# Feed-forward second matmul: last hidden chunk partly moved to the seven-product scheme, fixed PSUM banks, and residual transposes staged through DRAM

A Trainium2 kernel in Tile, reviewed for correctness before it was run.

## The reference

~~~python
import jax, jax.numpy as jnp
from jax import lax
import numpy as np
D_MODEL = 2048
BATCH = 1
SEQ = 512
DEPTH = 1
D_MIX = D_MODEL
D_CONV = D_MIX // 2
CONV_WIDTH = 3
N_HEADS = 8
HEAD_DIM = 128
D_ATTN = N_HEADS * HEAD_DIM
N_KV_HEADS = 2
GQA_GROUP = N_HEADS // N_KV_HEADS
D_KV = N_KV_HEADS * HEAD_DIM
N_BRANCH = 3
CMP_LEN = 32
CMP_STRIDE = 16
CMP_HIDDEN = 256
SLC_LEN = 64
N_SLC = 16
WINDOW = 512
Q_BLOCK = 128
ROPE_THETA = 10000.0
D_FF = 4 * D_MODEL
EPS = 1e-6
FORCE_BONUS = 1e4
D_IN = 3 * D_CONV + D_ATTN + 2 * N_BRANCH * D_KV + N_BRANCH * N_HEADS
kernel_name = "hybrid_shortconv_nsa_adaln_block"
def rms_norm(x, g):
    xf = x.astype(jnp.float32)
    y = xf * lax.rsqrt(jnp.mean(xf * xf, axis=-1, keepdims=True) + EPS)
    return (y * g.astype(jnp.float32)).astype(x.dtype)
def modulate(h, shift, scale):
    return h * (1 + scale[:, None, :]) + shift[:, None, :]
def rope_tables(seq):
    inv = ROPE_THETA ** (-jnp.arange(0, HEAD_DIM, 2, dtype=jnp.float32) / HEAD_DIM)
    ang = jnp.arange(seq, dtype=jnp.float32)[:, None] * inv[None, :]
    return jnp.cos(ang), jnp.sin(ang)
def apply_rope(x, cos, sin):
    xf = x.astype(jnp.float32)
    x1, x2 = jnp.split(xf, 2, axis=-1)
    c = cos[:, None, :]
    s = sin[:, None, :]
    return jnp.concatenate([x1 * c - x2 * s, x2 * c + x1 * s], axis=-1).astype(x.dtype)
def masked_softmax(s, mask):
    s = jnp.where(mask, s, jnp.finfo(jnp.float32).min)
    p = jax.nn.softmax(s, axis=-1)
    return jnp.where(mask, p, 0.0)
def split_points():
    sizes = [D_CONV, D_CONV, D_CONV, D_ATTN] + [D_KV] * (2 * N_BRANCH) + [N_BRANCH * N_HEADS]
    return [int(v) for v in np.cumsum(sizes)[:-1]]
def short_conv_mixer(u_b, u_c, u_h, conv_w, conv_b):
    v = u_c * u_h
    S = v.shape[1]
    vp = jnp.pad(v, ((0, 0), (CONV_WIDTH - 1, 0), (0, 0)))
    z = conv_b + sum(conv_w[k] * vp[:, k:k + S] for k in range(CONV_WIDTH))
    return u_b * z
def compress(kv, pe, w1, w2):
    S = kv.shape[2]
    n_cmp = (S - CMP_LEN) // CMP_STRIDE + 1
    idx = jnp.arange(n_cmp)[:, None] * CMP_STRIDE + jnp.arange(CMP_LEN)[None, :]
    blocks = kv[:, :, idx, :] + pe
    flat = blocks.reshape(blocks.shape[:3] + (CMP_LEN * HEAD_DIM,))
    return jax.nn.gelu(flat @ w1) @ w2
def nsa_attention(q, k_cmp, v_cmp, k_slc, v_slc, k_win, v_win, gates):
    B, _, S, _ = q.shape
    n_cmp = k_cmp.shape[2]
    n_slc = S // SLC_LEN
    top = min(N_SLC, n_slc)
    n_qb = S // Q_BLOCK
    scale = HEAD_DIM ** -0.5
    cmp_end = jnp.arange(n_cmp) * CMP_STRIDE + CMP_LEN - 1
    ci = jnp.arange(n_cmp)[:, None]
    sj = jnp.arange(n_slc)[None, :]
    cmp_to_slc = ((ci * CMP_STRIDE <= sj * SLC_LEN + SLC_LEN - 1)
                  & (ci * CMP_STRIDE + CMP_LEN - 1 >= sj * SLC_LEN)).astype(jnp.float32)
    k_blocks = k_slc.reshape(B, N_KV_HEADS, n_slc, SLC_LEN, HEAD_DIM)
    v_blocks = v_slc.reshape(B, N_KV_HEADS, n_slc, SLC_LEN, HEAD_DIM)
    pad = ((0, 0), (0, 0), (WINDOW, 0), (0, 0))
    k_wp = jnp.pad(k_win, pad)
    v_wp = jnp.pad(v_win, pad)
    bi = jnp.arange(B)[:, None, None, None]
    gi = jnp.arange(N_KV_HEADS)[None, :, None, None]
    blk_ids = jnp.arange(n_slc)[None, :]
    in_blk = jnp.arange(SLC_LEN)
    def one_block(qb):
        qs = qb * Q_BLOCK
        t = qs + jnp.arange(Q_BLOCK)
        qbk = lax.dynamic_slice_in_dim(q, qs, Q_BLOCK, axis=2).reshape(
            B, N_KV_HEADS, GQA_GROUP, Q_BLOCK, HEAD_DIM)
        s = jnp.einsum('bgrqd,bgnd->bgrqn', qbk, k_cmp).astype(jnp.float32) * scale
        p_cmp = masked_softmax(s, cmp_end[None, :] <= t[:, None])
        o_cmp = jnp.einsum('bgrqn,bgnd->bgrqd', p_cmp.astype(v_cmp.dtype), v_cmp)
        imp = jnp.einsum('bgrqn,nj->bgqj', p_cmp, cmp_to_slc)
        cur = (t // SLC_LEN)[:, None]
        valid = blk_ids * SLC_LEN <= t[:, None]
        forced = (blk_ids == 0) | (blk_ids == cur) | (blk_ids == cur - 1)
        score = jnp.where(valid, imp + jnp.where(forced, FORCE_BONUS, 0.0), -1.0)
        _, sel = lax.top_k(score, top)
        k_sel = k_blocks[bi, gi, sel].reshape(B, N_KV_HEADS, Q_BLOCK, top * SLC_LEN, HEAD_DIM)
        v_sel = v_blocks[bi, gi, sel].reshape(B, N_KV_HEADS, Q_BLOCK, top * SLC_LEN, HEAD_DIM)
        pos = (sel[..., None] * SLC_LEN + in_blk).reshape(B, N_KV_HEADS, Q_BLOCK, top * SLC_LEN)
        s = jnp.einsum('bgrqd,bgqkd->bgrqk', qbk, k_sel).astype(jnp.float32) * scale
        p = masked_softmax(s, (pos <= t[:, None])[:, :, None])
        o_slc = jnp.einsum('bgrqk,bgqkd->bgrqd', p.astype(v_sel.dtype), v_sel)
        kw = lax.dynamic_slice_in_dim(k_wp, qs, WINDOW + Q_BLOCK, axis=2)
        vw = lax.dynamic_slice_in_dim(v_wp, qs, WINDOW + Q_BLOCK, axis=2)
        kpos = (qs - WINDOW + jnp.arange(WINDOW + Q_BLOCK))[None, :]
        wmask = (kpos >= 0) & (kpos <= t[:, None]) & (kpos > t[:, None] - WINDOW)
        s = jnp.einsum('bgrqd,bgkd->bgrqk', qbk, kw).astype(jnp.float32) * scale
        p = masked_softmax(s, wmask)
        o_win = jnp.einsum('bgrqk,bgkd->bgrqd', p.astype(vw.dtype), vw)
        g = lax.dynamic_slice_in_dim(gates, qs, Q_BLOCK, axis=1).reshape(
            B, Q_BLOCK, N_KV_HEADS, GQA_GROUP, N_BRANCH).transpose(0, 2, 3, 1, 4)
        return g[..., 0:1] * o_cmp + g[..., 1:2] * o_slc + g[..., 2:3] * o_win
    out = lax.map(one_block, jnp.arange(n_qb))
    return out.transpose(1, 0, 4, 2, 3, 5).reshape(B, S, D_ATTN)
def setup_inputs(seed: int = 0) -> dict:
    key = jax.random.key(seed)
    ks = jax.random.split(key, 24)
    f32 = jnp.float32
    def nrm(k, shape, s):
        return jax.random.normal(k, shape, f32) * s
    L = DEPTH
    return {
        "x": nrm(ks[0], (BATCH, SEQ, D_MODEL), 1.0),
        "c": nrm(ks[1], (BATCH, D_MODEL), 1.0),
        "w_ada": nrm(ks[2], (L, D_MODEL, 6 * D_MODEL), 0.5 * D_MODEL ** -0.5),
        "b_ada": nrm(ks[3], (L, 6 * D_MODEL), 0.02),
        "norm1_g": 1.0 + nrm(ks[4], (L, D_MODEL), 0.02),
        "w_in": nrm(ks[5], (L, D_MODEL, D_IN), D_MODEL ** -0.5),
        "conv_w": nrm(ks[6], (L, CONV_WIDTH, D_CONV), CONV_WIDTH ** -0.5),
        "conv_b": nrm(ks[7], (L, D_CONV), 0.02),
        "cmp_pe_k": nrm(ks[8], (L, CMP_LEN, HEAD_DIM), 0.1),
        "cmp_pe_v": nrm(ks[9], (L, CMP_LEN, HEAD_DIM), 0.1),
        "cmp_w1_k": nrm(ks[10], (L, CMP_LEN * HEAD_DIM, CMP_HIDDEN), (CMP_LEN * HEAD_DIM) ** -0.5),
        "cmp_w2_k": nrm(ks[11], (L, CMP_HIDDEN, HEAD_DIM), CMP_HIDDEN ** -0.5),
        "cmp_w1_v": nrm(ks[12], (L, CMP_LEN * HEAD_DIM, CMP_HIDDEN), (CMP_LEN * HEAD_DIM) ** -0.5),
        "cmp_w2_v": nrm(ks[13], (L, CMP_HIDDEN, HEAD_DIM), CMP_HIDDEN ** -0.5),
        "gnorm_conv_g": 1.0 + nrm(ks[14], (L, D_CONV), 0.02),
        "gnorm_attn_g": 1.0 + nrm(ks[15], (L, D_ATTN), 0.02),
        "w_out": nrm(ks[16], (L, D_MIX, D_MODEL), D_MIX ** -0.5),
        "norm2_g": 1.0 + nrm(ks[17], (L, D_MODEL), 0.02),
        "w_ff1": nrm(ks[18], (L, D_MODEL, D_FF), D_MODEL ** -0.5),
        "w_ff2": nrm(ks[19], (L, D_FF, D_MODEL), D_FF ** -0.5),
        "normf_g": 1.0 + nrm(ks[20], (D_MODEL,), 0.02),
    }
def reference(x, c, w_ada, b_ada, norm1_g, w_in, conv_w, conv_b, cmp_pe_k, cmp_pe_v,
              cmp_w1_k, cmp_w2_k, cmp_w1_v, cmp_w2_v, gnorm_conv_g, gnorm_attn_g,
              w_out, norm2_g, w_ff1, w_ff2, normf_g):
    B, S, _ = x.shape
    cos, sin = rope_tables(S)
    mod_all = jnp.einsum('bd,ldm->lbm', jax.nn.silu(c), w_ada) + b_ada[:, None, :]
    cuts = split_points()
    def kv_heads(t, rope):
        t = t.reshape(B, S, N_KV_HEADS, HEAD_DIM)
        if rope:
            t = apply_rope(t, cos, sin)
        return t.transpose(0, 2, 1, 3)
    for l in range(DEPTH):
        sh1, sc1, g1, sh2, sc2, g2 = jnp.split(mod_all[l], 6, axis=-1)
        h = modulate(rms_norm(x, norm1_g[l]), sh1, sc1)
        u = h @ w_in[l]
        u_b, u_c, u_h, q, kc, vc, ksl, vsl, kwn, vwn, gl = jnp.split(u, cuts, axis=-1)
        y_conv = short_conv_mixer(u_b, u_c, u_h, conv_w[l], conv_b[l])
        q = apply_rope(q.reshape(B, S, N_HEADS, HEAD_DIM), cos, sin).transpose(0, 2, 1, 3)
        k_cmp = compress(kv_heads(kc, True), cmp_pe_k[l], cmp_w1_k[l], cmp_w2_k[l])
        v_cmp = compress(kv_heads(vc, False), cmp_pe_v[l], cmp_w1_v[l], cmp_w2_v[l])
        gates = jax.nn.sigmoid(gl.astype(jnp.float32)).astype(x.dtype).reshape(
            B, S, N_HEADS, N_BRANCH)
        y_attn = nsa_attention(q, k_cmp, v_cmp, kv_heads(ksl, True), kv_heads(vsl, False),
                               kv_heads(kwn, True), kv_heads(vwn, False), gates)
        mixed = jnp.concatenate([rms_norm(y_conv, gnorm_conv_g[l]),
                                 rms_norm(y_attn, gnorm_attn_g[l])], axis=-1)
        x = x + g1[:, None, :] * (mixed @ w_out[l])
        h = modulate(rms_norm(x, norm2_g[l]), sh2, sc2)
        x = x + g2[:, None, :] * (jnp.square(jax.nn.relu(h @ w_ff1[l])) @ w_ff2[l])
    return rms_norm(x, normf_g)
_drawn_inputs = setup_inputs
def setup_inputs(seed=0):
    import zlib
    import numpy as np
    out = dict(_drawn_inputs(seed))
    spreads = {}
    factors = {'norm1_g': 7.133,
     'conv_b': 191.53,
     'cmp_pe_k': 8.0,
     'cmp_pe_v': 13.234,
     'gnorm_conv_g': 112.316,
     'gnorm_attn_g': 109.901,
     'norm2_g': 18.091,
     'normf_g': 24.011}
    for name, (base, spread) in spreads.items():
        noise = np.random.default_rng([zlib.crc32(name.encode()), seed]).standard_normal(out[name].shape)
        drawn = base * np.exp(spread * noise) if base else spread * noise
        out[name] = __import__('jax').numpy.asarray(drawn.astype(out[name].dtype))
    for name, factor in factors.items():
        out[name] = (out[name] * factor).astype(out[name].dtype)
    return out
~~~

## The kernel before

This version passed the check below.

Parts that the change does not touch are left out, as marked.

~~~python
import math
from itertools import cycle
from contextlib import ExitStack
import concourse.bass as bass
import concourse.tile as tile
from concourse import mybir
from concourse._compat import with_exitstack
F32 = mybir.dt.float32
F32R = mybir.dt.float32r
BF16 = mybir.dt.bfloat16
AF = mybir.ActivationFunctionType
OP = mybir.AluOpType
AX = mybir.AxisListType
P = 128
T = 512
D = 2048
NK = D // P
HD = 128
NG = 2
NR = 4
NQ = T // P
NCMP = (T - 32) // 16 + 1
EPS = 1e-6
NEG = -1e30
SCALE = HD ** -0.5
BLOB = 1072
SLOT = 1024
NMAIN = 29
NSIDE = 7
NWA = 8
NBANK = 6
NLATE = 14
NATT = 3
NGATE = 6
NWARM = 3
SLACK = 4.0
MARGIN = 6.0
FAST = 378e3
V_BADA, V_N1, V_CW, V_CB, V_GC, V_GA, V_N2, V_C, V_ID, V_END = \
    0, 96, 112, 136, 144, 152, 160, 176, 192, 320
C_COS, C_SIN, C_MASK, C_CMASK, C_ROW, C_END = 0, 512, 1024, 1152, 1280, 1281
M_SH1, M_SC1, M_G1, M_SH2, M_SC2, M_G2 = range(6)
W_A, W_F, W_V, W_T = 64, 128, 134, 256
# ... lines 44 to 51 left out
class Order:
    RATE = 340e3
# ... lines 54 to 161 left out
    def emit(self):
# ... lines 163 to 181 left out
        for _, i in sorted(best[1]):
            ins = self.tc.keep_in_program_order(nodes[i].call())
            if nodes[i].born:
                if prev is not None:
                    self.tc.add_manual_dep(
# ... lines 187 to 277 left out
def hybrid_layer(ctx: ExitStack, tc: tile.TileContext, a, out):
    nc = tc.nc
    PSUM = bass.MemoryType.PSUM
    consts = ctx.enter_context(tc.tile_pool(name="consts", bufs=1))
    small = ctx.enter_context(tc.tile_pool(name="small", bufs=4))
    mainp = ctx.enter_context(tc.tile_pool(name="mainp", bufs=NMAIN))
    dram = ctx.enter_context(tc.tile_pool(name="dram", bufs=1, space=bass.MemoryType.DRAM))
    front = ExitStack()
    attc = front.enter_context(tc.tile_pool(name="attc", bufs=1))
    stage = front.enter_context(tc.tile_pool(name="stage", bufs=2))
    def slot(dtype=F32, name="m"):
        return mainp.tile([P, SLOT], dtype, name=name, tag="m")
# ... lines 290 to 295 left out
    ts = [small.tile([P, T], F32, name="t", tag="t", bufs=5) for _ in range(5)]
    scr, temps = ts[0].bitcast(BF16), cycle(ts[1:])
    accums = cycle([small.tile([P, T], F32, name="sacc", tag="acc2k", bufs=2) for _ in range(2)])
    wraw = cycle([stage.tile([P, BLOB + 16], F32, name="raw", bufs=3) for _ in range(3)])
    whl = cycle([[stage.tile([P, BLOB + 16], F32R, name=n) for n in ("wh", "wl")] for _ in range(2)])
    accs = cycle([small.tile([P, 2], F32, name="acc") for _ in range(4)])
    def temp(shape=(P, T), dtype=F32, name=None):
        t = next(temps)[:, :math.prod(shape[1:])].bitcast(dtype)
        if len(shape) == 4:
# ... lines 305 to 320 left out
    def weights(src, cols=1024, spare=False):
# ... lines 322 to 327 left out
        return wh, wl
    def split(dst, src):
        nc.scalar.activation(dst[:, 0], src, AF.Copy)
        nc.vector.tensor_tensor(out=dst[:, 1], in0=src, in1=dst[:, 0].bitcast(F32), op=OP.subtract)
# ... lines 332 to 341 left out
    vec = consts.tile([P, V_END], F32, name="vec")
# ... lines 343 to 350 left out
    attc_cst = attc.tile([P, 320], F32, name="cst")
# ... lines 352 to 357 left out
    ones = consts.tile([P, P], F32, name="ones")
    nc.vector.memset(ones, 1.0)
    eps = consts.tile([P, 1], F32, name="eps")
    nc.vector.memset(eps, EPS)
    mod = consts.tile([P, 96], F32, name="mod")
    aff = consts.tile([P, 2 * NK], F32, name="aff")
    cs = [pair(name="cs") for _ in range(2)]
    sc = small.tile([P, NK], F32, name="sc", bufs=1)
# ... lines 366 to 370 left out
    nc.scalar.activation(small.tile([P, 1], F32, name="junk", bufs=1), th[:, 0:1], AF.Sqrt, scale=0.0, bias=eps)
# ... lines 372 to 391 left out
    def col(which, k):
        return mod[:, which * NK + k:which * NK + k + 1]
    def row_norm(bank, square, width, dst, t0=0, t1=NQ):
        total = bank()
        for t in range(t0, t1):
# ... lines 397 to 399 left out
    def row_bcast(bank, total, width, dst):
        n = total.shape[-1]
        rs = small.tile([P, NQ], F32, name="rs", bufs=3)[:, :n]
# ... lines 403 to 423 left out
    side = proj.enter_context(tc.tile_pool(name="side", bufs=NSIDE, reuse_waits="tile"))
    psp = proj.enter_context(tc.tile_pool(name="psp", bufs=8, space=PSUM))
    banks = cycle([psp.tile([P, T], F32, name="ps") for _ in range(8)])
# ... lines 427 to 458 left out
    csd = [dram.tile([P, 2, T], F32, name=f"csd{i}") for i in range(2)]
# ... lines 460 to 465 left out
    def tokens(k, r):
        x = xs[k // 2][:, k % 2]
        if k < 3:
            nc.vector.scalar_tensor_tensor(out=x, in0=r, scalar=aff[:, k:k + 1], in1=x, op0=OP.mult, op1=OP.mult)
            h = side.tile([P, 2, T], F32R, name="h")
# ... lines 471 to 473 left out
        h = side.tile([P, 2, T], F32R, name="h") if k < NSIDE else pair(F32R, name="h_m")
# ... lines 475 to 507 left out
    kslc = [attc.tile([P, 2, 32 + T], F32R, name=f"kslc{g}") for g in range(NG)]
# ... lines 509 to 549 left out
    nc.scalar.activation(small.tile([P, 1], F32, name="junk", bufs=1), eps, AF.Tanh)
# ... lines 551 to 664 left out
    vcmp = attc.tile([P, NG, 2, P], F32R, name="vcmp")
# ... lines 666 to 668 left out
    attc.tile([P, 56], F32, name="fill")
# ... lines 670 to 775 left out
    gates = attc.tile([P, NQ, NG, NR, 3], F32, name="gates")
# ... lines 777 to 786 left out
    def values(g):
        pv = [both[i] for i in (4, 6, 7, 5)] if g else [bank() for _ in range(NQ)]
        for n, blk in enumerate(range(4) if g == 0 else (2, 3, 1, 0)):
            wh, wl = weights(a["w_v"][g * 4 + blk], BLOB)
            more_ada(1)
            tick()
            for j in range(4):
                k = blk * 4 + j
                s = slice(j * 268, (j + 1) * 268)
                for t in range(NQ):
                    c = slice(t * P, (t + 1) * P)
                    mm3(pv[t][:, :268], hs[k][:, 0, c], hs[k][:, 1, c], wh[:, s], wl[:, s],
                        n + j == 0, (n, j) == (3, 3), m=W_V)
            if g == 0 and blk == 1:
                with floating():
                    row_norm(other, sacc, 1024, rc)
                    nc.scalar.activation(small.tile([P, 1], F32, name="junk", bufs=1), rc[:, 0:1], AF.Tanh)
        vr = slot(name="vr")[:, :1024].rearrange("p (t c) -> p t c", t=NQ) if g else None
        for t in range(NQ):
            if g == 0:
                hold(g, t, pv[t])
            else:
                nc.scalar.activation(vr[:, t], pv[t][:, :256], AF.Copy)
            nc.scalar.activation(gate(g, t), pv[t][:, 256:268], AF.Tanh, scale=0.5)
            if g == 0:
# ... lines 812 to 820 left out
    def mixed(j):
# ... lines 822 to 824 left out
        m = pair(F32R, name="mix")
        split(m, y)
        mix.append(m)
    def heads(g):
# ... lines 829 to 837 left out
    def queries(g):
# ... lines 839 to 847 left out
        for n in range(NR):
            if n % 2 == 0:
                rp = pair(name="qr")
            raws.append(rp[:, n % 2])
            nc.scalar.activation(raws[-1], pq[n], AF.Copy)
    values(0)
    queries(0)
# ... lines 855 to 871 left out
    pa = att.enter_context(tc.tile_pool(name="pa", bufs=8, reuse_waits="tile"))
    pss = att.enter_context(tc.tile_pool(name="pss", bufs=3, space=PSUM, reuse_waits="tile"))
    psw = att.enter_context(tc.tile_pool(name="psw", bufs=2, space=PSUM, reuse_waits="tile"))
    psv = att.enter_context(tc.tile_pool(name="psv", bufs=1, space=PSUM, reuse_waits="tile"))
    pst = att.enter_context(tc.tile_pool(name="pst", bufs=2, space=PSUM, reuse_waits="tile"))
    ssq = attc.tile([P, NG, NQ], F32, name="ssq")
    x1 = []
    nc = tc.nc
    temps = cycle(ts)
    nc = order = Order(tc, mix[0].tensor.tag, NMAIN, passes=6)
    order.waits = True
    order.column = 0.000453
    order.table = 1
    pws = cycle([psw.tile([P, T], F32, name="pw") for _ in range(2)])
    scores = cycle([pss.tile([P, T], F32, name="s") for _ in range(3)])
    turned = cycle([pst.tile([P, T], F32, name="pt") for _ in range(2)])
    pvs = cycle([psv.tile([P, T], F32, name="pv")])
    ps_ = cycle([pa.tile([P, T], F32, name="p") for _ in range(8)])
    tts = cycle([pa.tile([P, 2, T], F32R, name="tt", bufs=3) for _ in range(3)])
    pcs = cycle([attc.tile([P, NR + 3, 32], F32, name="pc", bufs=2) for _ in range(2)])
    srs = cycle([attc.tile([P, P], F32, name="sr")])
    cols4 = {n: cycle([small.tile([P, NR], F32, name=n) for _ in range(4)]) for n in ("nm", "sm", "cf")}
    def out_conv(m):
        if m % 4 < 2:
            x1.append(slot(name="x1")[:, :1024].rearrange("p (c j t) -> p c j t", c=2, j=2))
            order.keep(x1[-1])
            for j in range(2):
                nc.sync.dma_start(out=x1[-1][:, :, j],
                                  in_=a["xr"][m // 4 * 2 + j, :, m % 2].rearrange("p (c t) -> p c t", c=2))
        ps = next(pws)
        wh, wl = oc.pop() if oc else weights(a["w_oc"][m])
# ... lines 903 to 909 left out
    def attention(g, qb):
        L = (qb + 1) * P
# ... lines 912 to 916 left out
        for b in (1, 2):
# ... lines 918 to 940 left out
            for r in range(NR):
                p = probs[b, r]
                if b == 2:
                    nc.scalar.activation(p[:, :L], p[:, :L], AF.Copy, scale=cf[:, r:r + 1])
                else:
                    nc.vector.tensor_scalar(p[:, :L], p[:, :L], cf[:, r:r + 1], None, op0=OP.mult)
# ... lines 947 to 972 left out
        def turn_over(src):
            pt = next(turned)
            for r, x in enumerate(src):
                nc.tensor.transpose(pt[:, r * P:(r + 1) * P], x, ident)
            if len(src) == 1:
                t = temp(name="own")
                nc.vector.tensor_tensor(out=t.rearrange("p (r n) -> p r n", r=NR),
                                        in0=pt[:, None, :P].to_broadcast([P, NR, P]),
                                        in1=own[:, :, None].to_broadcast([P, NR, P]), op=OP.mult)
                pt = t
            tt = next(tts)
            split(tt, pt)
            return tt
        tt = turn_over(jobs[0][0])
        for n, (_, v) in enumerate(jobs):
            ahead_tt = turn_over(jobs[n + 1][0]) if n + 1 < len(jobs) else None
            mm3_low(by_block(pv, "p (r i b) -> p r i b"), v[:, 0], v[:, 1], by_block(tt[:, 0]), by_block(tt[:, 1]),
                    n == 0, n + 1 == len(jobs))
            tt = ahead_tt
        sq = temp(name="sq")
        nc.scalar.activation(sq, pv, AF.Square)
        for r in range(NR):
            nc.scalar.activation(ya[g * NR + r][:, qc], pv[:, r * P:(r + 1) * P], AF.Copy)
        sr = next(srs)
        nc.vector.tensor_reduce(out=sr, in_=sq.rearrange("p (r t) -> p t r", r=NR), axis=AX.X, op=OP.add)
# ... lines 998 to 1004 left out
    for g in range(NG):
# ... lines 1006 to 1009 left out
        if g:
            for t in range(NQ):
                hold(g, t, vr[:, t])
                open_gate(g, t)
        for qb in range(NQ):
            attention(g, qb)
            for _ in range(1 + (g and qb < 3)):
                out_conv(m)
                m += 1
    tot = small.tile([P, NQ], F32, name="tot", bufs=1)
# ... lines 1020 to 1023 left out
    for j in range(8):
# ... lines 1025 to 1028 left out
        order.keep(mt)
        split(mt, y)
        mixa.append(mt)
    while m < NK:
        out_conv(m)
        m += 1
    late_ada(NATT, 4, nc.gpsimd)
    oa = [weights(a["w_oa"][k]) for k in range(2)]
    order.emit()
# ... lines 1038 to 1043 left out
    ffp = ffn.enter_context(tc.tile_pool(name="ffp", bufs=2, reuse_waits="tile"))
    psf = ffn.enter_context(tc.tile_pool(name="psf", bufs=8, space=PSUM, reuse_waits="tile"))
    HT = T // 2
    rw = cycle([ffp.tile([P, 1024], F32, name="rw", bufs=6) for _ in range(6)])
    ffp.tile([P, 48], F32, name="skip", bufs=1)
    gt = cycle([ffp.tile([P, 2, 2, HT], F32R, name="gt", bufs=3) for _ in range(3)])
    raw12 = cycle([ffp.tile([P, 1024], F32, name="gt", bufs=3) for _ in range(3)])
    gb = cycle([ffp.tile([P, 2, HT], F32R, name="gb", bufs=1)])
    p1s = cycle([ffp.tile([P, HT], F32, name="p1", bufs=3) for _ in range(3)])
    sg = {t: cycle([ffp.tile([P, 1024], d, name="sg", bufs=2) for _ in range(2)])
          for t, d in (("first", F32R), ("sums", F32))}
    hl = cycle([ffp.tile([P, n], F32R, name=f"hl{n}", bufs=b) for n, b in ((2176, 2), (2128, 1))
                for _ in range(b)])
    banks = cycle([psf.tile([P, T], F32, name="pf") for _ in range(8)])
    LO, HI = slice(0, HT), slice(HT, T)
    halves = (LO, HI)
    whole = slice(0, T)
    def bankf():
        return next(banks)
    def raw_blob(src):
        raw = next(rw)
        nc.sync.dma_start(out=raw, in_=src)
        return raw
    def hl_tile(lo=0):
# ... lines 1068 to 1074 left out
    def hilo(dst, src, minus=False):
        if len(dst[0].shape) == 3:
            src = src.rearrange("p (a b) -> p a b", a=2)
        if minus:
            nc.scalar.activation(dst[0], src, AF.Copy, scale=-1.0)
            nc.vector.scalar_tensor_tensor(out=dst[1], in0=src, scalar=-1.0, in1=dst[0].bitcast(F32),
                                           op0=OP.mult, op1=OP.subtract)
        else:
            nc.scalar.activation(dst[0], src, AF.Copy)
            nc.vector.tensor_tensor(out=dst[1], in0=src, in1=dst[0].bitcast(F32), op=OP.subtract)
        return dst
    def square_into(sacc, xm, c, first):
# ... lines 1087 to 1090 left out
        else:
            sq = temp(name="sq")[:, c]
            nc.scalar.activation(like(sq), xm, AF.Square)
            nc.vector.tensor_tensor(out=sacc[:, c], in0=sacc[:, c], in1=sq, op=OP.add)
    def residual(ps, m, c):
# ... lines 1096 to 1102 left out
        square_into(sacc, xm, c, m == 0)
    late_ada(len(behind), 4, nc.sync)
    x1d = [dram.tile([P, 2, 2, HT], F32, name=f"x1d{i}") for i in range(NK // 2)]
    sacc = accum()
    pm = [bankf() for _ in range(8)]
    for k in range(8):
        wh, wl = oa[k] if k < 2 else hilo(hl_tile(16), raw_blob(a["w_oa"][k]))
# ... lines 1110 to 1112 left out
    for i in range(8):
        residual(pm[i][:, whole], i, whole)
        if i % 4 > 1:
            j = i // 4 * 2 + i % 2
            nc.gpsimd.dma_start(out=x1d[j], in_=x1[j])
    kept = []
    for i in range(8):
# ... lines 1120 to 1123 left out
        elif i == 4:
            dst = [next(gt).rearrange("p a b c -> p (a b c)")
                   for _ in range(2)]
        else:
            dst = [slot(F32R, name="kw")[:, :1024] for _ in range(2)]
        kept.append(hilo(dst, raw_blob(a["w_oa2"][i])))
    def late_out(hf):
        ps = []
        for i in range(8):
            if i % 2 == 0:
                ps.append(bankf())
            wh, wl = kept[i]
            for k in range(8):
                mm3(ps[-1][:, halves[i % 2]], columns(wh, k), columns(wl, k), mixa[k][:, 0, halves[hf]],
                    mixa[k][:, 1, halves[hf]], k == 0, k == 7, m=W_F)
        for i in range(8):
            c = halves[hf]
            residual(ps[i // 2][:, halves[i % 2]], 8 + i, c)
            if i % 4 > 1:
                j = 4 + i // 4 * 2 + i % 2
                nc.gpsimd.dma_start(out=x1d[j][:, hf], in_=x1[j][:, hf])
    B1, U6, T5, B2, T7, B3, T4, G12 = range(8)
    r2 = accum("rc")
    tok = [[None] * 4 for _ in range(7)]
    def tslot():
        return slot(F32R, name="tk")[:, :4 * HT].rearrange("p (k h t) -> p k h t", k=2, h=2)
    def tsplit(dst, src):
        nc.scalar.activation(dst[:, :, 0], src, AF.Copy)
        nc.vector.tensor_tensor(out=dst[:, :, 1], in0=src, in1=dst[:, :, 0].bitcast(F32), op=OP.subtract)
    def sub(dst, x, y, op=OP.subtract):
        nc.vector.tensor_tensor(out=dst, in0=x, in1=y, op=op)
    def normed(i, hf):
        c = halves[hf]
        x = x1[i][:, hf]
        t = temp((P, 2, HT), name="xr")
        nc.vector.tensor_tensor(out=t, in0=x, in1=r2[:, None, c].to_broadcast([P, 2, HT]), op=OP.mult)
        for j in range(2):
            k = i // 2 * 4 + i % 2 + 2 * j
            nc.scalar.activation(x[:, j], t[:, j], AF.Identity, scale=aff[:, NK + k:NK + k + 1],
                                 bias=col(M_SH2, k))
    def half_norm(hf, dst):
        with floating():
            row_norm(bankf, sacc, D, dst, 2 * hf, 2 * hf + 2)
    def low_tokens():
        for i in range(8):
            normed(i, 0)
            b = (B1, B2)[i % 2]
            tok[b][i // 2] = tslot()
            tsplit(tok[b][i // 2], x1[i][:, 0])
    def high_tokens():
        for q in range(4):
            tok[T5][q], tok[B3][q] = tslot(), tslot()
            t5 = temp((P, 2, HT), name="t5")
            for u in range(2):
                normed(2 * q + u, 1)
            sub(t5, x1[2 * q][:, 1], x1[2 * q][:, 0])
            tsplit(tok[B3][q], x1[2 * q + 1][:, 1])
            tsplit(tok[T5][q], t5)
        for q in range(4):
            t7, u6, t4 = [temp((P, 2, HT), name="t") for _ in range(3)]
            x, y = x1[2 * q], x1[2 * q + 1]
            sub(t7, x[:, 1], y[:, 1])
            sub(u6, x[:, 0], t7)
            sub(t4, y[:, 0], u6)
            for i, t in ((T7, t7), (U6, u6), (T4, t4)):
                tok[i][q] = tslot()
                tsplit(tok[i][q], t)
    def plus(dst, x, src):
        if src is None:
            sub(dst, dst, x, OP.add)
        else:
            nc.gpsimd.dma_start(out=dst, in_=src, accum_op=OP.add)
    def operands(raw, minus=False, reset=False, have=None, add=None):
        a11, a21, a22, a12 = raw
        s1, s2 = [next(sg["sums"]) for _ in range(2)]
        sub(s1, a21, a22, OP.add)
        sub(s2, s1, a11, OP.add)
        yield hilo(hl_split() if reset else hl_tile(), a11)
        yield hilo(hl_tile(), s2)
        yield hilo(hl_tile(), s1, minus)
        yield hilo(hl_tile(), a12)
        plus(a21, a11, add and add[0])
        yield hilo(hl_tile(), a21)
        plus(s2, a12, add and add[1])
        yield hilo(hl_tile(), s2)
        yield have if have else hilo(hl_tile(), a22)
    def run(ps, w, toks, first, last, base=0, n=8, c=LO):
        wh, wl = w
        for k in range(n):
            t = toks[k // 2][:, k % 2]
            mm3(ps[:, c], columns(wh, base + k), columns(wl, base + k), t[:, 0], t[:, 1], first and k == 0, last and k == n - 1, True, W_F)
    CHAIN = {B1: ("a", True, False), U6: ("b", True, False), T5: ("c", True, False),
             B2: ("a", False, True), T7: ("b", False, False), B3: ("c", False, True),
             T4: ("b", False, True)}
    gd = [[[dram.tile([P, 2, 2, HT], F32R, name=f"g{f}_{i}_{j}") for j in range(2)] for i in range(8)]
          for f in range(8)]
    def outcome(p, x, y, zv):
        store = nc.sync if p >= 30 else nc.gpsimd
        if p >= 28:
            for src, idx in ((x, (B1, B2)), (y, (B3, G12))):
                g = next(gt)
                tsplit(g, src)
                for j in range(2):
                    store.dma_start(out=gd[7][idx[j]][p % 4 // 2][:, p % 2].bitcast(F32), in_=g[:, j].bitcast(F32))
            return
        z, v = zv
        sub(z[:, 0], x[:, 0], y[:, 1])
        sub(z[:, 1], y[:, 1], y[:, 0])
        sub(v[:, 0], z[:, 0], y[:, 0], OP.add)
        sub(v[:, 1], x[:, 1], v[:, 0])
        for src, idx in ((x, (B1, B2)), (z, (T5, T7)), (v, (U6, T4))):
            g = next(gt)
            tsplit(g, src)
            for j in range(2):
                store.dma_start(out=gd[p // 4][idx[j]][p % 4 // 2][:, p % 2].bitcast(F32), in_=g[:, j].bitcast(F32))
        g = next(gb)
        split(g, y[:, 0])
        store.dma_start(out=gd[p // 4][B3][p % 4 // 2][:, p % 2].bitcast(F32), in_=g.bitcast(F32))
    def ff1(p):
        raw = [raw_blob(a["w_f1"][p, b]) for b in range(4)]
        ps = {}
        x, y = temp((P, 2, HT), name="gx"), temp((P, 2, HT), name="gy")
        for i, w in enumerate(operands(raw, True, p % 4 == 3, add=[a["w_f1"][p, b] for b in (0, 3)] if p < 29 else None)):
            ch, first, last = CHAIN[i]
            if first:
                ps[ch] = bankf()
            run(ps[ch], w, tok[i], first, True)
            b = ps[ch][:, :HT]
            if i == B1:
                p1 = next(p1s)
                nc.scalar.activation(p1, b, AF.Copy)
            elif i == U6:
                sub(y[:, 1], p1, b)
            elif i == T5:
                sub(y[:, 0], b, p1, OP.add)
            elif i == B2:
                nc.scalar.activation(x[:, 0], b, AF.Relu)
            elif i == T7:
                sub(y[:, 0], b, y[:, 0])
            elif i == B3:
                sub(y[:, 1], b, y[:, 1], OP.add)
                nc.scalar.activation(y, y, AF.Relu)
                nc.scalar.activation(y, y, AF.Square)
            elif i == T4:
                sub(x[:, 1], b, p1)
                nc.scalar.activation(x[:, 1], x[:, 1], AF.Relu)
        nc.scalar.activation(x, x, AF.Square)
        outcome(p, x, y, [temp((P, 2, HT), name="gz") for _ in range(2)])
    A11, A21, A22, A12 = range(4)
    NP = 2
    plan = [(p, b, i, u, 0, i == B1) for p in range(NP)
            for b, i, u in ((A11, B1, 0), (A21, B1, 1), (A12, B2, 0), (A22, B2, 1))]
    for p, blobs in ((1, (A21, A12, A22, A11)), (0, (A21, A22, A11, A12))):
        for n, b in enumerate(blobs):
            u = int(b in (A21, A22))
            plan.append((p, b, T5 if b in (A11, A21) else B3, u, 1,
                         all((c in (A21, A22)) != u for c in blobs[:n])))
    makes = {0: (5,), 2: (6,), 4: (7,), 8: (11,), 9: (14,), 10: (15,)}
    stay = {8: 5, 9: 6, 10: 7, 12: 1, 13: 3}
    made, results, firsts = {}, {}, {}
    spare = slot(name="snap")[:, :1024]
    gsums = [spare[:, j * HT:(j + 1) * HT] for j in (2, 3)]
    def make(n):
        p, b = plan[n][:2]
        if n == 1:
            dst = [next(sg["first"]) for _ in range(2)]
        elif n == 3:
            dst = [next(gt).rearrange("p a b c -> p (a b c)")
                   for _ in range(2)]
        else:
            dst = hl_tile() if n % 4 else hl_split()
        made[n] = hilo(dst, raw_blob(a["w_f1"][p, b]))
    def results_of(p):
        x, y, z, v = [temp((P, 2, HT)) for _ in range(4)]
        for u in range(2):
            nc.scalar.activation(x[:, u], results[p, u][:, LO], AF.Relu)
            sub(y[:, 1 - u], firsts[p, u], results[p, u][:, HI], OP.add)
        nc.scalar.activation(x, x, AF.Square)
        nc.scalar.activation(y, y, AF.Relu)
        nc.scalar.activation(y, y, AF.Square)
        outcome(p, x, y, (z, v))
    def gate_part(s):
        gsum, b = gsums[s // 8 % 2], s % 8
        order.margin = MARGIN
        nc.sync.dma_start(out=spare[:, :T], in_=a["w_gate"][s])
        order.margin = 0.0
        for j in range(2):
            w, c = spare[:, j * HT:(j + 1) * HT], sc[:, 2 * b + j:2 * b + j + 1]
            if b + j == 0:
                nc.vector.tensor_scalar(gsum, w, c, None, op0=OP.mult)
            else:
                nc.vector.scalar_tensor_tensor(out=gsum, in0=w, scalar=c, in1=gsum, op0=OP.mult, op1=OP.add)
    def gate_sum(n):
        total, gsum = bankf(), gsums[n % 2]
        m = M_G2 * NK + NK - NGATE + 2 * n
        for i in range(2):
# ... lines 1320 to 1322 left out
    def part(n):
        p, b, i, u, hf, first = plan[n]
        if hf == 0 and first:
            results[p, u] = bankf()
        run(results[p, u], made[stay.get(n, n)], tok[i], first, True, c=halves[hf])
        if i == B1:
            firsts[p, u] = spare[:, (2 * p + u) * HT:(2 * p + u + 1) * HT] if p < 2 \
                else next(p1s)
            nc.scalar.activation(firsts[p, u], results[p, u][:, LO], AF.Copy)
        for m in makes.get(n, ()):
            make(m)
# ... lines 1334 to 1357 left out
    gdr = dram.tile([NK, P], F32, name="gdr")
# ... lines 1359 to 1365 left out
    def blocks(n):
        src = a["w_f2"][n]
        a11, a21, a22, s = [], [], [], []
        first = n < 2
        for c in range(2):
            for tiles, b in ((a21, 1), (a22, 2)):
                tiles.append(raw_blob(src[b, c]))
            s.append(next(sg["sums"]))
            sub(s[c], a21[c], a22[c], OP.add)
        for c in range(2):
            a11.append(raw_blob(src[0, c]))
        yield [hilo(hl_tile(), s[c]) for c in range(2)]
        for c in range(2):
            sub(s[c], s[c], a11[c], OP.add)
            plus(a21[c], a11[c], None if first else src[0, c])
        yield [hilo(hl_tile(), s[c]) for c in range(2)]
        a12 = [slot(name="a12")[:, :1024] if first else next(raw12) for _ in range(2)]
        for c in range(2):
            nc.sync.dma_start(out=a12[c], in_=src[3, c])
        for c in range(2):
            plus(s[c], a12[c], None if first else src[3, c])
        for x in (a11, a21, a12, a22, s):
            yield [hilo(hl_tile(), x[c]) for c in range(2)]
    CHAIN = ((T5, "c", True), (U6, "b", True), (B1, "a", True), (T7, "b", False), (B2, "a", False),
             (T4, "b", False), (B3, "c", False))
    GOES = {U6: (1, 0, True, True), T5: (1, 1, True, True), B2: (0, 0, False, True), T7: (1, 1, False, False),
            B3: (1, 0, False, False), T4: (0, 1, False, True)}
    def seven(f, U):
        ps = {}
        for (i, ch, first), ws in zip(CHAIN, blocks(2 * f + U)):
            if first:
                ps[ch] = [bankf() for _ in range(2)]
            for c, w in enumerate(ws):
                for t in range(2):
                    turned(ps[ch][t], w, tok[i], t, c, first and c == 0, c == 1)
            for t in range(2):
                b = ps[ch][t]
                if i == B1:
                    x = base[2 * U + t]
                    if f == 0:
                        nc.scalar.activation(x, b, AF.Copy)
                    else:
                        sub(x, b, x, OP.add)
                    continue
                h, u, neg, new = GOES[i]
                x = part_of(h, t, U, u)
                if new and f == 0:
                    nc.scalar.activation(x, b, AF.Copy, scale=-1.0 if neg else 1.0)
                else:
                    sub(x, x, b, OP.subtract if neg else OP.add)
    def add_base(U):
        for t in range(2):
            b = base[2 * U + t]
            for h, u, neg in ((1, 0, False), (1, 1, True), (0, 1, True)):
                x = part_of(h, t, U, u)
                sub(x, x, b, OP.subtract if neg else OP.add)
    def residual_of(h, t, U, u, xr):
        ps = next(turns)
        for i in range(4):
            nc.tensor.transpose(ps[:, i * P:(i + 1) * P], xr[i % 2][:, h, i // 2, t * P:(t + 1) * P], ident)
        return ps
    def gated(x, h, t, U, u, xr):
        sub(x, x, gate[U][:, u * T:(u + 1) * T], OP.mult)
        sub(x, x, residual_of(h, t, U, u, xr), OP.add)
    def squares(x, h, t, n):
        nc.scalar.activation(temp(name="sq")[:, :x.shape[-1]], x, AF.Square, accum_out=ssum[2 * h + t][:, n:n + 1])
    pieces = [(h, t) for h in range(2) for t in range(2)]
    def residuals(U, u):
        xr = [slot(name="xr")[:, :1024].rearrange("p (c j t) -> p c j t", c=2, j=2) for _ in range(2)]
        for j in range(2):
            nc.sync.dma_start(out=xr[j], in_=x1d[4 * U + 2 * u + j])
        return xr
    def gate_later(U, u, last=False):
        xr = residuals(U, u)
        for h, t in pieces:
            def job(h=h, t=t):
                x = part_of(h, t, U, u)
                gated(x, h, t, U, u, xr)
                if not last:
                    squares(x, h, t, 2 * U + u)
                if (U, u) == (0, 1):
                    sub(xt[2 * h + t], xt[2 * h + t], normg[0], OP.mult)
            waiting.append(job)
    def some(n):
        for _ in range(min(n, len(waiting))):
            waiting.pop(0)()
    def four(U, u):
        src = a["w_f2"][14 + U]
        jobs = [(k, b, c) for k, b in enumerate((1, 2) if u else (0, 3)) for c in range(2)]
        if (U, u) != (1, 1):
            ps = [next(outs) for _ in pieces]
            for k, b, c in jobs:
                w = hilo(hl_tile(), raw_blob(src[b, c]))
                for n, (h, t) in enumerate(pieces):
                    turned(ps[n], w, quads[h][k], t, c, k == c == 0, k == c == 1)
                some(1)
            for n, (h, t) in enumerate(pieces):
                x = part_of(h, t, U, u)
                sub(x, x, ps[n], OP.add)
            gate_later(U, u)
            return
        held = [hl_tile() for _ in range(3)] + [[slot(F32R, name="hw")[:, :1024] for _ in range(2)]]
        ws = [hilo(dst, raw_blob(src[b, c])) for dst, (_, b, c) in zip(held, jobs)]
        for h, t in pieces:
            ps = next(outs)
            for w, (k, b, c) in zip(ws, jobs):
                turned(ps, w, quads[h][k], t, c, k == c == 0, k == c == 1)
            some(2)
            step = HT if (h, t) == pieces[-1] else T
            for n in range(T // step):
                c = slice(n * step, (n + 1) * step)
                x, y = part_of(h, t, U, u)[:, c], temp(name="gb")[:, :step]
                sub(y, ps[:, c], gate[U][:, u * T:(u + 1) * T][:, c], OP.mult)
                sub(x, x, y, OP.add)
                squares(x, h, t, 3 + n)
            finish(h, t, 3 + T // step)
    def finish(h, t, n):
        i = 2 * h + t
        rs = small.tile([P, NQ], F32, name="rs", bufs=3)[:, :1]
        nc.vector.tensor_reduce(out=rs, in_=ssum[i][:, :n], axis=AX.X, op=OP.add)
        nc.scalar.activation(rs, rs, AF.Sqrt, scale=1.0 / D, bias=eps)
        nc.vector.reciprocal(rs, rs)
        x = xt[4 + i]
        for c in (slice(T, 2 * T), slice(0, T)) if i == 3 else (slice(0, 2 * T),):
            nc.vector.scalar_tensor_tensor(out=x[:, c], in0=x[:, c], scalar=rs[:, 0:1], in1=normg[1][:, c], op0=OP.mult,
                                           op1=OP.mult)
            nc.sync.dma_start(out=out[i][:, 1024 + c.start:1024 + c.stop], in_=x[:, c])
        x = xt[i]
        nc.scalar.activation(x, x, AF.Copy, scale=rs[:, 0:1])
        (nc.scalar if i == 3 else nc.gpsimd).dma_start(out=out[i][:, :1024], in_=x)
    for f in range(7):
        for i, _, _ in CHAIN:
            for j in range(2):
                tok[i][j] = tslot()
                nc.sync.dma_start(out=tok[i][j].bitcast(F32), in_=gd[f][i][j].bitcast(F32))
        for U in range(2):
            if f == 0:
                xt += [slot(name="xt")[:, :1024] for _ in range(4)]
                if U:
                    base += [next(temps) for _ in range(2)]
                    temps = cycle([next(temps) for _ in range(3)])
            seven(f, U)
        if f == 1:
            nc.sync.dma_start(out=gdr.rearrange("k p -> p k"), in_=mod[:, M_G2 * NK:])
    quads = [[None] * 2 for _ in range(2)]
    for i, (h, k) in ((B1, (0, 0)), (B2, (0, 1)), (G12, (1, 0)), (B3, (1, 1))):
        quads[h][k] = [tslot() for _ in range(2)]
        for j in range(2):
            nc.sync.dma_start(out=quads[h][k][j].bitcast(F32), in_=gd[7][i][j].bitcast(F32))
    def over_tokens(src, name):
        tiles = []
        for U in range(2):
            tiles.append(slot(name=name)[:, :1024])
            nc.sync.dma_start(out=tiles[-1], in_=bass.AP(tensor=src.tensor, offset=src.offset + U * 1024, ap=[[0, P], [1, 1024]]))
        return tiles
    gate = over_tokens(gdr, "gate")
    normg = over_tokens(a["normf"], "normg")
    ssum = [small.tile([P, 8], F32, name="ssum", bufs=4) for _ in range(4)]
    last8 = [bankf() for _ in range(8)]
    outs, turns = cycle(last8[:6]), cycle(last8[6:])
    waiting = []
    for U in (1, 0):
        add_base(U)
    gate_later(1, 1, True)
    for U in range(2):
        for u in range(2):
            four(U, u)
    order.emit()
    ffn.close()
def _stored(np, m):
    return np.arange(2 * m).reshape(m, 2).T.reshape(-1)
def _in_turn(np, m):
    return np.arange(2 * m).reshape(2, m).T.reshape(-1)
def _shape_constants(np):
    half = HD // 2
    inv = np.float32(10000.0) ** (-np.arange(0, HD, 2, dtype=np.float32) / np.float32(HD))
    ang = np.arange(T, dtype=np.float32)[None, :] * inv[:, None].astype(np.float32)
    cos, sin = np.cos(ang).astype(np.float32), np.sin(ang).astype(np.float32)
    cst = np.zeros((P, C_END), np.float32)
# ... lines 1545 to 1549 left out
    n = np.arange(32)
    for b in range(NQ):
        ok = (16 * n[None, :] + 31 <= b * P + i[:, None]) & (n[None, :] < NCMP)
        cst[:, C_CMASK + b * 32:C_CMASK + (b + 1) * 32] = np.where(ok, 0.0, NEG)
    cst[:, C_ROW] = i >= 31
    return cst
def _layouts(np, x, c, w_ada, b_ada, norm1_g, w_in, conv_w, conv_b, cmp_pe_k, cmp_pe_v, cmp_w1_k,
# ... lines 1557 to 1562 left out
    def cols(v):
        return v.reshape(-1, P).T
    def quads(w):
        w = w.reshape(-1, 2, 2, P, 1024)
        return np.stack([w[:, 0, 0], w[:, 1, 0], w[:, 1, 1], w[:, 0, 1]], axis=1)
# ... lines 1568 to 1570 left out
    d["xt"] = xt.reshape(NK // 2, P, 2, T // P, P)[..., _stored(np, W_A)].reshape(xt.shape)
    d["xr"] = xt.reshape(NK // 2, P, 2, 2, T // 2)[..., _in_turn(np, W_F)].reshape(xt.shape)
    early = D * 6 - P * NGATE
    d["w_ada"] = w_ada[0][:, :early].T.reshape(-1, P, 2, 1024).transpose(0, 2, 1, 3).reshape(-1, P, 1024)
# ... lines 1575 to 1592 left out
    d["w_oa2"] = tiles(w_out[0][1024:, 1024:])
    d["w_f1"] = quads(w_ff1[0].reshape(8, 2, P, 32, 2, P).transpose(3, 4, 1, 2, 0, 5))
    f2 = w_ff2[0].reshape(8, 2, 2, 2, P, 2, 2, T)[..., _stored(np, W_T)].transpose(0, 5, 6, 3, 1, 4, 2, 7)
    f2 = f2.reshape(16, 2, 2, 2, P, 1024)
# ... lines 1597 to 1599 left out
OUT_SHAPE = (NQ, P, D)
# ... lines 1601 to 1606 left out
def kernel(**inputs):
# ... lines 1608 to 1613 left out
    args = {k[3:]: nc.dram_tensor(k, v.shape, mybir.dt.from_np(v.dtype), kind="ExternalInput").ap()
            for k, v in arrays.items()}
    out = nc.dram_tensor("out", OUT_SHAPE, F32, kind="ExternalOutput").ap()
# ... lines 1617 to 1621 left out
~~~

## The change

The last of the eight hidden chunks used to go through the plain four-product path for both output column halves. Its half `U = 0` now runs through `seven`, so `outcome` also stores the combined operands for `p >= 28`, and `four` keeps only `U = 1`. The residual transposes move into trips `f = 2..5`: their results are parked in the DRAM tile `resd` and later added to the gated output by an accumulating DMA. PSUM banks in this phase come from a fixed list `fb`, with six for the three chains and two for the transposes.

~~~diff
--- before.py
+++ after.py
@@ -1143,9 +1143,9 @@
                 j = 4 + i // 4 * 2 + i % 2
                 nc.gpsimd.dma_start(out=x1d[j][:, hf], in_=x1[j][:, hf])
     B1, U6, T5, B2, T7, B3, T4, G12 = range(8)
     r2 = accum("rc")
-    tok = [[None] * 4 for _ in range(7)]
+    tok = [[None] * 4 for _ in range(8)]
     def tslot():
         return slot(F32R, name="tk")[:, :4 * HT].rearrange("p (k h t) -> p k h t", k=2, h=2)
     def tsplit(dst, src):
         nc.scalar.activation(dst[:, :, 0], src, AF.Copy)
@@ -1218,15 +1218,8 @@
     gd = [[[dram.tile([P, 2, 2, HT], F32R, name=f"g{f}_{i}_{j}") for j in range(2)] for i in range(8)]
           for f in range(8)]
     def outcome(p, x, y, zv):
         store = nc.sync if p >= 30 else nc.gpsimd
-        if p >= 28:
-            for src, idx in ((x, (B1, B2)), (y, (B3, G12))):
-                g = next(gt)
-                tsplit(g, src)
-                for j in range(2):
-                    store.dma_start(out=gd[7][idx[j]][p % 4 // 2][:, p % 2].bitcast(F32), in_=g[:, j].bitcast(F32))
-            return
         z, v = zv
         sub(z[:, 0], x[:, 0], y[:, 1])
         sub(z[:, 1], y[:, 1], y[:, 0])
         sub(v[:, 0], z[:, 0], y[:, 0], OP.add)
@@ -1235,11 +1228,12 @@
             g = next(gt)
             tsplit(g, src)
             for j in range(2):
                 store.dma_start(out=gd[p // 4][idx[j]][p % 4 // 2][:, p % 2].bitcast(F32), in_=g[:, j].bitcast(F32))
-        g = next(gb)
-        split(g, y[:, 0])
-        store.dma_start(out=gd[p // 4][B3][p % 4 // 2][:, p % 2].bitcast(F32), in_=g.bitcast(F32))
+        for j, i in enumerate((B3, G12) if p >= 28 else (B3,)):
+            g = temp((P, 2, HT), F32R, name="g12") if j else next(gb)
+            split(g, y[:, j])
+            store.dma_start(out=gd[p // 4][i][p % 4 // 2][:, p % 2].bitcast(F32), in_=g.bitcast(F32))
     def ff1(p):
         raw = [raw_blob(a["w_f1"][p, b]) for b in range(4)]
         ps = {}
         x, y = temp((P, 2, HT), name="gx"), temp((P, 2, HT), name="gy")
@@ -1376,9 +1370,9 @@
             a11.append(raw_blob(src[0, c]))
         yield [hilo(hl_tile(), s[c]) for c in range(2)]
         for c in range(2):
             sub(s[c], s[c], a11[c], OP.add)
-            plus(a21[c], a11[c], None if first else src[0, c])
+            plus(a21[c], a11[c], src[0, c] if n == 14 else None)
         yield [hilo(hl_tile(), s[c]) for c in range(2)]
         a12 = [slot(name="a12")[:, :1024] if first else next(raw12) for _ in range(2)]
         for c in range(2):
             nc.sync.dma_start(out=a12[c], in_=src[3, c])
@@ -1389,13 +1383,15 @@
     CHAIN = ((T5, "c", True), (U6, "b", True), (B1, "a", True), (T7, "b", False), (B2, "a", False),
              (T4, "b", False), (B3, "c", False))
     GOES = {U6: (1, 0, True, True), T5: (1, 1, True, True), B2: (0, 0, False, True), T7: (1, 1, False, False),
             B3: (1, 0, False, False), T4: (0, 1, False, True)}
+    fb = [bankf() for _ in range(8)]
+    turns = cycle(fb[6:])
     def seven(f, U):
-        ps = {}
-        for (i, ch, first), ws in zip(CHAIN, blocks(2 * f + U)):
-            if first:
-                ps[ch] = [bankf() for _ in range(2)]
+        n = 2 * f + U
+        ps = {"cba"[i] if n % 2 == 0 else "abc"[i]: fb[2 * i:2 * i + 2] for i in range(3)}
+        for (i, ch, first), ws in zip(CHAIN, blocks(n)):
+            some(1)
             for c, w in enumerate(ws):
                 for t in range(2):
                     turned(ps[ch][t], w, tok[i], t, c, first and c == 0, c == 1)
             for t in range(2):
@@ -1423,11 +1419,20 @@
         ps = next(turns)
         for i in range(4):
             nc.tensor.transpose(ps[:, i * P:(i + 1) * P], xr[i % 2][:, h, i // 2, t * P:(t + 1) * P], ident)
         return ps
-    def gated(x, h, t, U, u, xr):
+    resd = dram.tile([2 * NQ, 2, P, T], F32, name="resd")
+    def turn_residual(U, u):
+        xr = residuals(U, u)
+        for h, t in pieces:
+            def job(h=h, t=t):
+                r = temp(name="res")
+                nc.scalar.activation(r, residual_of(h, t, U, u, xr), AF.Copy)
+                nc.sync.dma_start(out=resd[4 * U + 2 * h + t, u], in_=r)
+            waiting.append(job)
+    def gated(x, h, t, U, u):
         sub(x, x, gate[U][:, u * T:(u + 1) * T], OP.mult)
-        sub(x, x, residual_of(h, t, U, u, xr), OP.add)
+        nc.gpsimd.dma_start(out=x, in_=resd[4 * U + 2 * h + t, u], accum_op=OP.add)
     def squares(x, h, t, n):
         nc.scalar.activation(temp(name="sq")[:, :x.shape[-1]], x, AF.Square, accum_out=ssum[2 * h + t][:, n:n + 1])
     pieces = [(h, t) for h in range(2) for t in range(2)]
     def residuals(U, u):
@@ -1435,13 +1440,12 @@
         for j in range(2):
             nc.sync.dma_start(out=xr[j], in_=x1d[4 * U + 2 * u + j])
         return xr
     def gate_later(U, u, last=False):
-        xr = residuals(U, u)
         for h, t in pieces:
             def job(h=h, t=t):
                 x = part_of(h, t, U, u)
-                gated(x, h, t, U, u, xr)
+                gated(x, h, t, U, u)
                 if not last:
                     squares(x, h, t, 2 * U + u)
                 if (U, u) == (0, 1):
                     sub(xt[2 * h + t], xt[2 * h + t], normg[0], OP.mult)
@@ -1451,15 +1455,15 @@
             waiting.pop(0)()
     def four(U, u):
         src = a["w_f2"][14 + U]
         jobs = [(k, b, c) for k, b in enumerate((1, 2) if u else (0, 3)) for c in range(2)]
-        if (U, u) != (1, 1):
+        if u == 0:
             ps = [next(outs) for _ in pieces]
             for k, b, c in jobs:
                 w = hilo(hl_tile(), raw_blob(src[b, c]))
                 for n, (h, t) in enumerate(pieces):
                     turned(ps[n], w, quads[h][k], t, c, k == c == 0, k == c == 1)
-                some(1)
+                some(2)
             for n, (h, t) in enumerate(pieces):
                 x = part_of(h, t, U, u)
                 sub(x, x, ps[n], OP.add)
             gate_later(U, u)
@@ -1492,13 +1496,18 @@
             nc.sync.dma_start(out=out[i][:, 1024 + c.start:1024 + c.stop], in_=x[:, c])
         x = xt[i]
         nc.scalar.activation(x, x, AF.Copy, scale=rs[:, 0:1])
         (nc.scalar if i == 3 else nc.gpsimd).dma_start(out=out[i][:, :1024], in_=x)
+    def load(f, i):
+        for j in range(2):
+            tok[i][j] = tslot()
+            nc.sync.dma_start(out=tok[i][j].bitcast(F32), in_=gd[f][i][j].bitcast(F32))
+    waiting = []
     for f in range(7):
         for i, _, _ in CHAIN:
-            for j in range(2):
-                tok[i][j] = tslot()
-                nc.sync.dma_start(out=tok[i][j].bitcast(F32), in_=gd[f][i][j].bitcast(F32))
+            load(f, i)
+        if 2 <= f <= 5:
+            turn_residual((f - 2) // 2, f % 2)
         for U in range(2):
             if f == 0:
                 xt += [slot(name="xt")[:, :1024] for _ in range(4)]
                 if U:
@@ -1506,31 +1515,30 @@
                     temps = cycle([next(temps) for _ in range(3)])
             seven(f, U)
         if f == 1:
             nc.sync.dma_start(out=gdr.rearrange("k p -> p k"), in_=mod[:, M_G2 * NK:])
-    quads = [[None] * 2 for _ in range(2)]
-    for i, (h, k) in ((B1, (0, 0)), (B2, (0, 1)), (G12, (1, 0)), (B3, (1, 1))):
-        quads[h][k] = [tslot() for _ in range(2)]
-        for j in range(2):
-            nc.sync.dma_start(out=quads[h][k][j].bitcast(F32), in_=gd[7][i][j].bitcast(F32))
+    for i, _, _ in CHAIN:
+        load(7, i)
     def over_tokens(src, name):
         tiles = []
         for U in range(2):
             tiles.append(slot(name=name)[:, :1024])
             nc.sync.dma_start(out=tiles[-1], in_=bass.AP(tensor=src.tensor, offset=src.offset + U * 1024, ap=[[0, P], [1, 1024]]))
         return tiles
     gate = over_tokens(gdr, "gate")
+    ssum = [small.tile([P, 8], F32, name="ssum", bufs=4) for _ in range(4)]
+    add_base(1)
+    gate_later(1, 1, True)
+    seven(7, 0)
+    load(7, G12)
+    quads = [[tok[B1], tok[B2]], [tok[G12], tok[B3]]]
+    outs = cycle(fb[6:] + fb[2:6])
     normg = over_tokens(a["normf"], "normg")
-    ssum = [small.tile([P, 8], F32, name="ssum", bufs=4) for _ in range(4)]
-    last8 = [bankf() for _ in range(8)]
-    outs, turns = cycle(last8[:6]), cycle(last8[6:])
-    waiting = []
-    for U in (1, 0):
-        add_base(U)
-    gate_later(1, 1, True)
-    for U in range(2):
-        for u in range(2):
-            four(U, u)
+    add_base(0)
+    for u in range(2):
+        gate_later(0, u)
+    for u in range(2):
+        four(1, u)
     order.emit()
     ffn.close()
 def _stored(np, m):
     return np.arange(2 * m).reshape(m, 2).T.reshape(-1)
~~~

## The check

The check is the build for the chip, then a run in the instruction-level simulator with its race detector on. The run must end, and the outputs must be finite and agree with the reference within bounds. The ways it can end:

A. it passes
B. a data race: two accesses to the same memory (SBUF, PSUM or DRAM) that nothing orders, a PSUM bank conflict among them
C. a semaphore race: a wait that different increments can meet, or an increment or clear that is not ordered with a wait and can change what the wait sees
D. deadlock or hang: instructions wait on each other for ever, whether the build finds the cycle, the simulator stops, or the run times out
E. NaN or inf turns up in an output or on the way
F. wrong values: finite, but they differ from the reference by more than the check allows
G. a read of memory that was never written or still holds another tile's data, or an access out of bounds
H. the build refuses the kernel: no space, an operand or instruction that the hardware rules do not allow, or a check of the builder such as low-precision accumulation
I. the chip stops the program with an error

## The review, before the run

**Operands of chunk 7.** For `p = 28..31`, `outcome` now falls through to the common stores. Indices `p % 4 // 2` and `p % 2` cover both tiles and both slices of B1, B2, T5, T7, U6, T4 and B3. G12 comes from `y[:, 1]`, as the removed branch had it. `x` and `y` are not modified by the `z`/`v` arithmetic. `load(7, i)` reads only what was written, and `tok` has eight rows, so `tok[G12]` exists.

**Temps in ff1.** `x, y, z, v` plus `g12` are five draws from `cycle(ts)`, which holds five tiles, so `g12` overwrites none of the four. The F32R view is 2·256 = 512 words, one whole tile.

**Temps against `base`, the place of least trust.** The old loop over `f` drew no temps while `base` was live. Now `r = temp(name="res")` runs at `f = 2..5`. At `f == 0, U == 1`, two tiles go to `base`, and `cycle([next(temps) for _ in range(3)])` takes the next three. Two plus three is the ring of five, so they are disjoint. `base[0:2]` is created in lines not shown.

**Algebra.** `four` uses blocks 0, 3 for `u = 0` and 1, 2 for `u = 1`. That is the A11, A12, A21, A22 naming of `blocks`, so `w_f2[14]` suits `seven`. `add_base(1)` follows `seven(6, 1)`, the last addition to `base[2:4]`. `add_base(0)` follows `seven(7, 0)`. Part (1,1) is gated before its last product, and `four(1, 1)` multiplies that product by the gate itself, as before.

**PSUM.** Even `n` puts c, b, a on `fb[0:2]`, `fb[2:4]`, `fb[4:6]`; odd `n` reverses a and c. Each `t` has a whole bank. Every chain opens with `first and c == 0` in its own bank, so another group's written-bits are not cleared. `turns` uses `fb[6:]` only in `f = 2..5`. `outs` reuses 6, 7, 2–5 afterwards, opening with `k == c == 0`. They are the same eight Tile tiles, so bank ordering is tracked.

**Job counts.** Each of `f = 2..5` queues four jobs and `seven` offers 14 `some(1)` calls per `f`, so the queue empties. `gate_later(1, 1, True)` adds four jobs against seven calls in `seven(7, 0)`. Eight jobs for `U = 0` meet four `some(2)` calls in `four(1, 0)`. The four of (1,0) run within the first two pieces of `four(1, 1)`, each before its `finish`. `ssum` columns 0–3 (0–4 for the last piece) are all written before the reduce.

**`resd`.** (0,0), (0,1), (1,0), (1,1) times four pieces write all 16 slabs. Write and read use the identical slice `resd[4 * U + 2 * h + t, u]`. The Trainium skill (DMA: Bandwidth & Descriptors) says an accumulating DMA needs earlier accesses to the same bytes complete. The multiply, the accumulate and `squares` all name the same part, so Tile makes them wait. Accumulation is on gpsimd, where that page requires it.

**Slots, 29 of tag m.** In program order: 8 `xt` + 14 `tok` + 2 `xr` + `spare` = 25 in the middle trips; 8 + 14 + 2 gate + `spare` = 25 at `seven(7, 0)`. At the end, 8 + 8 operands + 2 gate + 2 norm + 2 `hw` = 22. No tile is needed past capacity. `rw` takes six per `blocks` call, its full ring, as before.

**Build.** There are no new SBUF or PSUM pools or tags; `resd` is DRAM. Closures (`some`, `waiting`, `pieces`, `gate`, `normg`) are bound before their first call. `turned` already took four-entry `tok[i]` lists, so `quads` of those lists is safe.

**Numerics.** One more of eight chunks uses a scheme already used for seven. The copy and add through DRAM are fp32.

Remaining doubt lies in `Order`, which is mostly not shown and reorders slot births.

A 85%, B 3%, C 1%, D 4%, E 1%, F 3%, G 1%, H 2%, I 0%

Forecast: A

## The result

The version passed the check. It also gave the right result on a Trainium2 chip.

## Which parts matter

Each of these was run through the same check:

- the change without its part at lines 1239 to 1380 (from `g = next(gb)`) of the kernel before: produced NaN or inf ("NonfiniteError: g7_7_0_5713 has 131072 nan elements, 100%")

## Why

**The last chunk's operands.** `load(7, i)` fetches the seven chain operands of chunk 7, and `load(7, G12)` fetches the eighth. With the early return gone, `p = 28..31` stores B1, B2, T5, T7, U6 and T4 in the common loop. B3 and G12 go out in `for j, i in enumerate((B3, G12) if p >= 28 else (B3,))`. Over the four values, `p % 4 // 2` and `p % 2` reach both tiles and both slices.

The run with a part left out decides this point for G12. Without lines 1239 to 1380 the check stopped with "g7_7_0_5713 has 131072 nan elements, 100%". By the name pattern `g{f}_{i}_{j}` that is chunk 7, operand 7 (G12), tile 0. The count 131072 equals 128·2·2·256, the whole tile. The removed return held the old G12 store, so the new loop is its only writer.

That part also contains the edit to `plus(a21[c], ...)`, and the run says nothing about it separately. By the code, both forms add `a11` to `a21`. One does it with a vector add; the other, now used only for `n == 14`, with an accumulating DMA from the same weights.

**Temps.** In `ff1`, `x`, `y`, two `gz` and `g12` make five draws from five tiles, so `g12` lands on none of the others. A sixth draw at that point would have returned the tile of `x`. In the second phase, two tiles go to `base` and three stay in `temps`, so `r = temp(name="res")` cannot overwrite those two. Keeping all five in the ring would have let a residual replace a partial sum (not run).

**PSUM.** Each of the six chain tiles is one bank and `turns` has `fb[6:]`, so no bank holds two open groups. Even `n` places c, b, a on the three pairs, and odd `n` places a, b, c. `outs` takes `fb[6:] + fb[2:6]`, which leaves out `fb[0:2]`, where chain c of `n = 14` finishes last. Reuse is through the same eight tiles, whose accesses Tile tracks.

**Sums.** `add_base(1)` comes after the last `seven(f, 1)`, which is `f = 6`. `add_base(0)` comes after `seven(7, 0)`. Moving `add_base(0)` before `seven(7, 0)` would drop chunk 7's B1 product from three of the quarters for `U = 0` (not run).

**Residuals.** `turn_residual((f - 2) // 2, f % 2)` gives (0,0), (0,1), (1,0), (1,1) for `f = 2..5`. Each queues four jobs, and the two `seven` calls of a trip offer 14 calls of `some(1)`. All 16 slabs of `resd` are therefore traced before the first job that reads one. Write and read use the same index, `resd[4 * U + 2 * h + t, u]`. The multiply by `gate`, the accumulating DMA and `squares` name the same part, so Tile orders them.

**The tail.** Eight jobs for `U = 0` meet four `some(2)` calls in `four(1, 0)`. The four jobs for (1,0) run in the first two pieces of `four(1, 1)`. Piece 0's `finish` comes after its own job, so `ssum` columns 0 to 3 are filled; the last piece also fills column 4. With `some(1)` in `four(1, 0)`, four `U = 0` jobs would be left over. The first pieces would then reach `finish` before some of their squares (not run).

**Not settled.** The pass does not show how close the values lie to the allowed error, nor how `Order` arranged the slot births. No run isolates the bank assignment, the `resd` path or the `plus` edit.

## On a chip

A simulator pass leaves open whether the accumulating DMA into `x` keeps its distance from other accesses on silicon: the Trainium skill (DMA: Bandwidth & Descriptors) says another DMA's write that lands between its read and its write is lost. Here that distance rests on Tile's dependencies in the code, and this version also gave the right result on a Trainium2 chip.

## The review in hindsight

The forecast was right. The deciding step was tracing producers for the new loads: "G12 comes from `y[:, 1]`, as the removed branch had it." The run without that part failed on exactly that operand's tile. The temp split of two and three, the bank table and the job counts were also worked out with numbers and agree with the code.

There is one real gap. The edit to `plus(a21[c], a11[c], src[0, c] if n == 14 else None)` is never mentioned, although it changes how the sum is formed for most `n`. Reading `plus` would have closed it in a line: both branches add the same weights. The doubt left on `Order` was fair, and the pass ends it only for this version.

## What to carry to other kernels

When a special-case branch is removed and its work merged into the common path, list every DRAM tile that is loaded later and find its remaining store. In the run shown, leaving the merged store out left G12's tile unwritten, and the check reported it as all NaN. When work is moved earlier into a loop, recount the rings it draws from against the tiles still live, and recount the queued jobs against the calls that drain them. An accumulating DMA needs the earlier accesses to its destination finished and the later ones held until it completes, so check that something orders each of them with it.
